# A change to a kernel

A Trainium2 kernel in Tile for eight cores. Each change is traced through the code before it is run; then its result is given, and at the end why.

## The inputs

From the reference program:

~~~python
D_MODEL = 1024
BATCH = 1
SEQ = 256
DEPTH = 2
EPS = 1e-6
HEAD_DIM = 64
ATT_HEADS = 4
ATT_WIDTH = ATT_HEADS * HEAD_DIM
DILATED_PATTERNS = ((128, 1), (512, 4), (2048, 16))
ATT_BLOCK = 128
REL_BUCKETS = 32
REL_MAX_DISTANCE = 2048
GLA_HEADS = 4
GLA_DK = 64
GLA_DV = 128
GLA_RANK = 16
GLA_TAU = 16.0
GLA_CHUNK = 64
CONV_CH = 256
CONV_WIDTH = 3
MIX_WIDTH = ATT_WIDTH + GLA_HEADS * GLA_DV + CONV_CH
SPLIT_SIZES = (ATT_WIDTH, ATT_WIDTH, ATT_WIDTH,
               GLA_HEADS * GLA_DK, GLA_HEADS * GLA_DK,
               GLA_HEADS * GLA_DV, GLA_HEADS * GLA_DV,
               GLA_RANK,
               CONV_CH, CONV_CH, CONV_CH)
IN_COLS = 3 * ATT_WIDTH + 2 * GLA_HEADS * GLA_DK + 2 * GLA_HEADS * GLA_DV + GLA_RANK + 3 * CONV_CH
FFN_DENSE = 2816
N_EXPERTS = 8
TOP_K = 2
FFN_EXPERT = 3584
N_DENSE = (DEPTH + 1) // 2
N_MOE = DEPTH // 2
kernel_name = "hybrid_dilated_gla_shortconv_moe"
_drawn_inputs = setup_float32
def setup_float32(seed: int = 0) -> dict:
    key = jax.random.key(0)
    ks = jax.random.split(key, 20)
    f32 = jnp.float32
    def nrm(k, shape, fan_in):
        return jax.random.normal(k, shape, f32) * fan_in ** -0.5
    def gain(k, shape):
        return 1.0 + 0.02 * jax.random.normal(k, shape, f32)
    return {
        "x": jax.random.normal(ks[0], (BATCH, SEQ, D_MODEL), f32),
        "w_mix_in": nrm(ks[1], (DEPTH, D_MODEL, IN_COLS), D_MODEL),
        "w_mix_out": nrm(ks[2], (DEPTH, MIX_WIDTH, D_MODEL), MIX_WIDTH),
        "g_mix": gain(ks[3], (DEPTH, D_MODEL)),
        "rel_bias": 0.2 * jax.random.normal(ks[4], (REL_BUCKETS, ATT_HEADS), f32),
        "gla_w_gate": nrm(ks[5], (DEPTH, GLA_RANK, GLA_HEADS * GLA_DK), GLA_RANK),
        "gla_b_gate": 0.1 * jax.random.normal(ks[6], (DEPTH, GLA_HEADS * GLA_DK), f32),
        "gla_g_norm": gain(ks[7], (DEPTH, GLA_DV)),
        "conv_w": nrm(ks[8], (DEPTH, CONV_WIDTH, CONV_CH), CONV_WIDTH),
        "g_ffn": gain(ks[9], (DEPTH, D_MODEL)),
        "ffn_w1": nrm(ks[10], (N_DENSE, D_MODEL, FFN_DENSE), D_MODEL),
        "ffn_w3": nrm(ks[11], (N_DENSE, D_MODEL, FFN_DENSE), D_MODEL),
        "ffn_w2": nrm(ks[12], (N_DENSE, FFN_DENSE, D_MODEL), FFN_DENSE),
        "moe_router": nrm(ks[13], (N_MOE, D_MODEL, N_EXPERTS), D_MODEL),
        "moe_w1": nrm(ks[14], (N_MOE, N_EXPERTS, D_MODEL, FFN_EXPERT), D_MODEL),
        "moe_w3": nrm(ks[15], (N_MOE, N_EXPERTS, D_MODEL, FFN_EXPERT), D_MODEL),
        "moe_w2": nrm(ks[16], (N_MOE, N_EXPERTS, FFN_EXPERT, D_MODEL), FFN_EXPERT),
        "g_final": gain(ks[17], (D_MODEL,)),
    }
def setup_float32(seed=0):
    import zlib
    import numpy as np
    out = dict(_drawn_inputs(seed))
    spreads = {}
    factors = {}
    for name, (base, spread) in spreads.items():
        noise = np.random.default_rng([zlib.crc32(name.encode()), seed]).standard_normal(out[name].shape)
        drawn = base * np.exp(spread * noise) if base else spread * noise
        out[name] = __import__('jax').numpy.asarray(drawn.astype(out[name].dtype))
    for name, factor in factors.items():
        out[name] = (out[name] * factor).astype(out[name].dtype)
    return out
def setup_inputs():
    return {k: jnp.asarray(v).astype(jnp.bfloat16) for k, v in setup_float32(0).items()}
~~~

## The kernel

This version passes the check below. Parts that the changes do not touch are left out, as marked.

~~~python
import contextlib
import math
import numpy as np
import concourse.bass as bass
from concourse import mybir
F32 = mybir.dt.float32
F16 = mybir.dt.float16
BF = mybir.dt.bfloat16
ACT = mybir.ActivationFunctionType
ALU = mybir.AluOpType
AX = mybir.AxisListType
ENG = mybir.EngineType
# ... lines 13 to 21 left out
N_MIX = 18
# ... lines 23 to 47 left out
def _tables():
    onehot = np.zeros((32, 384), np.float16)
    lnm = np.full((1, 384), -1e30, np.float32)
# ... lines 51 to 59 left out
    half = np.concatenate([np.eye(128), s < t[:, :128], s <= t % 128], axis=1).astype(np.float16)
    flip = np.eye(128, dtype=np.float32)[::-1].copy()
    return onehot, lnm, half, flip
def kernel(tc, ins, outs):
    nc = tc.nc
    V, A, P, T, S = nc.vector, nc.scalar, nc.gpsimd, nc.tensor, nc.sync
    onehot_np, lnm_np, half_np, flip_np = _tables()
    with contextlib.ExitStack() as st:
# ... lines 68 to 71 left out
        def tile(name, shape, dt=F32, bufs=1):
            return sb.tile(shape, dt, name=name, tag=name, bufs=bufs)
        def big(dt=F16):
# ... lines 75 to 77 left out
        def tmp(n=256, p=128):
            return sb.tile([128, 258], F32, name="tmp", tag="tmp", bufs=12)[0:p, 0:n]
        def ring(k):
            return mw.tile([128, 2048], BF, name="w", tag="w").rearrange("p (k f) -> p k f", k=k)
        def spare():
            return mw.tile([128, 2048], F16, name="w16", tag="w")
        def bank(dt=F32):
            return ps.tile([128, 512 if dt == F32 else 1024], dt, name="bank", tag="bank", bufs=8)
        def act(out, in_, func, bias=0.0, scale=1.0):
            return A.activation(out=out, in_=in_, func=func, bias=bias, scale=scale)
        def ts(out, in0, s1, op0, s2=None, op1=None, eng=V):
            if op1 is None:
                return eng.tensor_scalar(out=out, in0=in0, scalar1=s1, scalar2=None, op0=op0)
            return eng.tensor_scalar(out=out, in0=in0, scalar1=s1, scalar2=s2, op0=op0, op1=op1)
        def tt(out, in0, in1, op, eng=V):
            return eng.tensor_tensor(out=out, in0=in0, in1=in1, op=op)
        def stt(out, in0, scalar, in1, op0, op1, eng=V):
            return eng.scalar_tensor_tensor(out=out, in0=in0, scalar=scalar, in1=in1, op0=op0, op1=op1)
        def const(name, arr, dt, q=A):
            t = tile(name, list(arr.shape), dt)
            q.dma_start(out=t[:], in_=nc.inline_tensor(arr, name="tab_" + name)[:, :])
            return t
        def xbuf(name, shape, dt=F16):
            t = tile(name, shape, dt)
            shared.append(t[:])
            return t[:]
        shared = []
        mg = hr2 = xbuf("xa", [128, 8, 256])
        hTb = hr = xbuf("xb", [128, 8, 256])
        recv = xbuf("xc", [128, 8, 256])
        yr2 = recv[0:80]
# ... lines 109 to 114 left out
        A.preload_act_table_set("natural_log_exp_and_others")
        x_rows = big(BF).rearrange("p (t d) -> p t d", t=2)
        xin = ins["x"][0].rearrange("(t p) d -> p t d", p=128)
        for t in range(2):
            S.dma_start(out=x_rows[:, t, :], in_=xin[:, t, :])
        gm_b = tile("gm_b", [128, 8], BF)
        rb_b = tile("rb_b", [32, 1], BF)
# ... lines 122 to 130 stand in the diff
        vec2_b = tile("vec2_b", [128, 40], BF)
        vec2 = tile("vec2", [128, 40], F32)
        def small(col, n, src, p0=0, p1=128):
            vec_b_ = vec_b if 10 <= col < 20 else vec2_b
            with nc.allow_non_contiguous_dma(reason="small vectors"):
                S.dma_start(out=vec_b_[p0:p1, col : col + n], in_=src)
        ident, strict, causal = half[:, 0:128], half[:, 128:256], half[:, 256:512]
        pid = S.partition_id()
        j = S.snap(pid // 2)
        par = S.snap(pid % 2)
# ... lines 141 to 175 stand in the diff
            if gate is not None:
                tc.add_manual_dep(
                    d.ins, gate.ins.name,
                    mybir.DependencyInfo(mybir.DependencyClass.Sync, mybir.DependencyReason.DATA),
                    reason="paced load",
                )
        def moe_loads():
            while True:
                for g in range(14):
                    f = slice(256 * g, 256 * g + 256)
                    for name in ("moe_w1", "moe_w3"):
                        t = ring(8)
                        yield t, ins[name][0, 0][:, f].rearrange("(k p) f -> p k f", p=128)
                    t = ring(2)
                    yield t, ins["moe_w2"][0, 0][f, :].rearrange("(k p) f -> p k f", p=128)
# ... lines 191 to 193 left out
        def prefetch(n, gate=None):
            for _ in range(n):
                if not halves:
                    if len(units) == 42:
                        return
                    t, src = next(moe_iter)
                    units.append(t)
                    h = t.shape[1] // 2
                    halves.extend([(t[:, 0:h], src[:, 0:h]), (t[:, h:], src[:, h:])])
                load(*halves.pop(0), gate)
        V.memset(vec_b[:], 0.0)
        V.memset(vec2_b[:], 0.0)
        ones16 = tile("ones16", [128, 512], F16)
        V.memset(ones16[:], 1.0)
        eps = tile("eps", [128, 1])
        V.memset(eps[:], EPS)
        onesb = tile("onesb", [128, 128], BF)
        V.memset(onesb[:], 1.0)
        onesf = tile("onesf", [128, 128], F32)
        V.memset(onesf[:], 1.0)
        def warm(n):
            b = bank()
            for _ in range(n):
                T.matmul(b[:], lhsT=ones16[:, 0:128], rhs=ones16[:], start=True, stop=True)
# ... lines 218 to 245 stand in the diff
            A.activation(out=junk[:], in_=x_rows[:, t, :], func=ACT.Square, accum_out=ssx[:, t : t + 1])
# ... lines 247 to 252 stand in the diff
            for t in range(2):
                T.transpose(tp[:, 128 * t : 128 * t + 128], x_rows[:, t, 128 * k : 128 * k + 128], identb[:])
            if k % 2 == 0:
# ... lines 256 to 295 stand in the diff
        small(24, 8, ins["moe_router"][0])
        fw = {}
        for name in ("ffn_w1", "ffn_w3"):
            for h in range(2):
                t = mw.tile([128, 2048], BF, name="w", tag="w")[:, 0:1408].rearrange("p (k f) -> p k f", k=4)
                load(t, ins[name][0, 512 * h : 512 * h + 512, :].rearrange("(k p) f -> p k f", p=128))
                fw[name, h] = t
        fw2 = [ring(2), ring(2)]
        load(fw2[0], ins["ffn_w2"][0, 0:256, :].rearrange("(k p) f -> p k f", p=128))
        load(fw2[1][0:96, 0, :], ins["ffn_w2"][0, 256:352, :])
        prefetch(N_START)
        def gather(pairs):
            got = []
            for d, src_, pat in pairs:
                sem = sems.pop(0)
                got.append((sem, cc.remote_dma_broadcast_einops(d, src_, remote_sem=sem, repeat=pat), d))
            for sem, inc, d in got:
                cc.wait_inc(sem, inc, acquire=[d])
        def alltoall(dst, src_):
# ... lines 315 to 390 stand in the diff
            pr = tile("pr", [128, 384], F16)
            parts = ((0, 0, 256), (1, 256, 128))
            for t, c, n in parts:
                V.tensor_tensor_reduce(
                    out=lg[:, c : c + n], in0=sb_[:, c : c + n], in1=bias[:, 256 - n : 256], scale=1.0, scalar=-3e38,
# ... lines 396 to 479 stand in the diff
            after(ready)
            rr = tile("rr", [128, 258])
            def rstd(cols=True):
                rb = bank()
                T.matmul(rb[:, 0:256], lhsT=onesf[0:8, :], rhs=sall, start=True, stop=True)
                for t in range(2 if cols else 0):
                    T.matmul(
                        rb[:, 256 + t : 257 + t], lhsT=sall[:, 128 * t : 128 * t + 128], rhs=onesf[0:8, 0:1], start=True, stop=True
                    )
                n = 258 if cols else 256
                act(rr[:, 0:n], rb[:, 0:n], ACT.Ln, bias=eps[:], scale=1.0 / 1024)
# ... lines 491 to 514 stand in the diff
        pend = None
        for f, (f0, m) in enumerate(fts):
            b1, b3 = bank(), bank()
            for b, w in ((b1, "ffn_w1"), (b3, "ffn_w3")):
                for k in range(8):
                    T.matmul(
                        b[0:m, 0:256], lhsT=fw[w, k // 4][:, k % 4, f0 : f0 + m], rhs=hT[:, k, :], start=(k == 0), stop=(k == 7)
                    )
            a1, a3, s1 = tmp(), tmp(), tmp()
            tt(a1[0:m], b1[0:m, 0:256], rbc[0:m], ALU.mult)
            act(s1[0:m], a1[0:m], ACT.Exp, scale=-1.0)
            act(s1[0:m], s1[0:m], ACT.Ln, bias=1.0)
            act(s1[0:m], s1[0:m], ACT.Exp, scale=-1.0)
            if pend is not None:
                pend()
            tt(a3[0:m], b3[0:m, 0:256], rbc[0:m], ALU.mult)
            tt(a3[0:m], a3[0:m], a1[0:m], ALU.mult)
            def pend(m=m, f=f, s1=s1, a3=a3):
                tt(gT[0:m, f, :], s1[0:m], a3[0:m], ALU.mult)
        pend()
        part = big8()
        pbs = [bank() for _ in range(4)]
# ... lines 537 to 544 left out
                        start=(f == 0 and r % 2 == 0),
                        stop=(f == 2 and r % 2 == 1),
                    )
        for r in range(0, 8, 2):
            dst = part[:, r : r + 2, :].rearrange("p a b -> p (a b)")
            if r % 4 == 0:
# ... lines 551 to 569 stand in the diff
        for t in range(2):
            T.matmul(lb[:, 9 * t + 8 : 9 * t + 9], lhsT=sq[:, 128 * t : 128 * t + 128], rhs=onesb[:, 0:1], start=True, stop=True)
        tp = bank(F16)
        for t in range(2):
            T.transpose(tp[:, 128 * t : 128 * t + 128], xg[:, 128 * t : 128 * t + 128], ident)
        lp = tile("lp", [128, 18])
        V.tensor_copy(lp[:], lb[:, 0:18])
        xr = tile("xr", [128, 256], F16)
        hr_ready = act(xr[:], tp[:, 0:256], ACT.Copy)
        warm(WARM)
        gather([(la, lp[:], "R p f -> S p R f"), (hr, xr[:], "R p f -> S p R f")])
        ls = tile("ls", [128, 2, 9])
        V.tensor_reduce(
            out=ls[:].rearrange("p a b -> p (a b)"), in_=la.rearrange("p r c -> p c r"), axis=AX.X, op=ALU.add
        )
        r0 = tile("r0", [128, 2])
        act(r0[:], ls[:, :, 8], ACT.Ln, bias=eps[:], scale=1.0 / 1024)
        act(r0[:], r0[:], ACT.Exp, scale=-0.5)
# ... lines 588 to 591 left out
        bc8 = lambda ap: ap.to_broadcast([128, 2, 8])
        sel = tile("sel", [128, 2, 8])
        tt(sel[:], logit, bc8(top[:, :, 1:2]), ALU.is_ge)
        sel16 = tile("sel16", [128, 2, 8], F16)
        V.tensor_copy(sel16[:], sel[:])
        pb = bank()
# ... lines 598 to 602 left out
        stt(pos[:], pb[:, 0:16].rearrange("p (a b) -> p a b", a=2), 1.0, sel[:], ALU.add, ALU.mult)
        own = tile("own", [128, 2])
        V.tensor_copy(own[:], pos[:, :, bass.ds(vpid, 1)].rearrange("p a b -> p (a b)"))
        dif = tile("dif", [128, 2, 9])
        def weights_of_experts():
# ... lines 608 to 610 left out
            tt(dif[:, :, 0:8], logit, bc8(top[:, :, 0:1]), ALU.subtract)
            tt(dif[:, :, 8:9], top[:, :, 1:2], top[:, :, 0:1], ALU.subtract)
            tt(dif[:], dif[:], r0[:].unsqueeze(2).to_broadcast([128, 2, 9]), ALU.mult)
            act(dif[:], dif[:], ACT.Exp)
# ... lines 615 to 626 left out
        def flip_weights(sw, c, t, swT):
# ... lines 628 to 630 left out
            dst = swT[0:c, t].rearrange("p e k -> p (e k)")
# ... lines 632 to 640 left out
        def moe_pass(base, cap, weights, aside=()):
# ... lines 642 to 646 left out
            for r in range(0, 8, per):
# ... lines 648 to 658 left out
                src = b[:, 0 : n * cap].rearrange("p (a b) -> p a b", a=n)
# ... lines 660 to 663 left out
            yb = [bank() for _ in range(8 // per)]
# ... lines 665 to 687 left out
            def gate(g):
                b = bank()
                first(b, weights[3 * g])
                se = tile("se", [128, 2 * REST], F32, bufs=2)[:, 0:n]
                act(se, b[:, 0:n], ACT.Exp, scale=-1.0)
                act(se, se, ACT.Ln, bias=1.0)
                act(se, se, ACT.Exp, scale=-1.0)
                tt(se, se, b[:, 0:n], ALU.mult)
                return se
            def up_proj(g, se):
                b = bank()
                first(b, weights[3 * g + 1])
                ge = tile("ge", [128, 2 * REST], F16, bufs=3)[:, 0:n]
                tt(ge, se, b[:, 0:n], ALU.mult)
                gets.append(ge.rearrange("p (a b) -> p a b", a=2))
            for g in range(13):
                se = gate(g)
                if g == 12:
                    last = gate(13)
# ... lines 707 to 715 left out
            for i, b in enumerate(yb):
                src = b[:, 0 : per * cap].rearrange("p (a b) -> p a b", a=per)
                if i % 2 == 0:
                    V.tensor_copy(yT[:, per * i : per * i + per, :], src)
                else:
                    act(yT[:, per * i : per * i + per, :], src, ACT.Copy)
            return yT
        def rows_of(yT, c0, c, y):
            for h in range(2):
                b = bank(F16)
                for r in range(4):
                    T.transpose(b[0:c, 128 * r : 128 * r + 128], yT[:, 4 * h + r, c0 : c0 + c], ident)
                src = b[0:c, 0:512].rearrange("p (r d) -> p r d", r=4)
                if h:
# ... lines 730 to 736 stand in the diff
                )
        def add_up(b, terms, last):
            for t in range(2):
                for n, (swT, y, c) in enumerate(terms):
                    for e in range(8):
                        T.matmul(
                            b[:, 128 * t : 128 * t + 128],
                            lhsT=swT[0:c, t, e, :],
                            rhs=y[:, e, :],
# ... lines 746 to 756 stand in the diff
            T.matmul(b[:, 0:128], lhsT=onesf[:], rhs=dgf[:], start=True, stop=True)
            act(gbc[:], b[:, 0:128], ACT.Copy)
        sws = []
        def more_weights():
            weights_of_experts2()
            sws.extend(slot_weights(0, CAP, t) for t in range(2))
            if FALLBACK:
                sws.append(nc.values_load(cnt[0:1, 0:1], min_val=0, max_val=256))
        swT = big().rearrange("p (t e k) -> p t e k", t=2, e=8)
        prefetch(84, hr_ready)
# ... lines 767 to 771 left out
                5: final_gain2,
                7: lambda: flip_weights(sws[0], CAP, 0, swT),
                10: lambda: flip_weights(sws[1], CAP, 1, swT),
            }
        )
# ... lines 777 to 783 stand in the diff
            with tc.If(sws[2] > CAP):
                again = []
                for _ in range(42):
                    t, src = next(moe_iter)
                    load(t, src)
                    again.append(t)
# ... lines 790 to 794 left out
                add_up(
                    xb,
# ... lines 797 to 799 left out
        add_up(xb, [(swT, yr, CAP)], True)
        x2 = xb[:, 0:256].rearrange("p (a b) -> p a b", a=2)
        sp = tile("sp", [128, 2])
        xg2 = tile("xg2", [128, 2, 128], F16)
        for t in range(2):
            A.activation(out=junk[:, 0:128], in_=x2[:, t, :], func=ACT.Square, accum_out=sp[:, t : t + 1])
        tt(xg2[:], x2, gbc[:].unsqueeze(1).to_broadcast([128, 2, 128]), ALU.mult)
        gather([(sa, sp[:], "R p f -> S p R f"), (hr2, xg2[:].rearrange("p a b -> p (a b)"), "R p f -> S p R f")])
        s2 = tile("s2", [128, 2])
        V.tensor_reduce(out=s2[:], in_=sa.rearrange("p r c -> p c r"), axis=AX.X, op=ALU.add)
        act(s2[:], s2[:], ACT.Ln, bias=eps[:], scale=1.0 / 1024)
        act(s2[:], s2[:], ACT.Exp, scale=-0.5)
        of = big(BF).rearrange("p (t d) -> p t d", t=2)
        for t in range(2):
            for h in range(2):
                ts(
                    of[:, t, 512 * h : 512 * h + 512].rearrange("p (r d) -> p r d", r=4),
                    hr2[:, 4 * h : 4 * h + 4, 128 * t : 128 * t + 128],
                    s2[:, t : t + 1],
                    ALU.mult,
                )
                q = A if h else S
                q.dma_start(
                    out=outs[0][0, 128 * t : 128 * t + 128, 512 * h : 512 * h + 512], in_=of[:, t, 512 * h : 512 * h + 512]
                )
~~~

## The check

Each version is built for the chip and then run in the instruction-level simulator with its race detector on. The run must end, and the outputs must be finite and agree with the reference within bounds. A version can fail by a data race, a semaphore race, a deadlock, NaN or inf, wrong values, a read of memory that it has not written, or a refusal by the build. The simulator fills memory that was never written with NaN and refuses most reads of bytes that still belong to an earlier tile. Tile gives a tile its slot at its first write; tiles of one tag take their slots in the order in which the code first writes them, while other ready work may be reordered; a deadlock over slots is found when the kernel is built.

## Change 1, to the kernel above

~~~diff
--- before.py
+++ after.py
@@ -122,9 +122,13 @@
         vec_b = tile("vec_b", [128, 40], BF)
         vec = tile("vec", [128, 40], F32)
         wg = tile("wg", [128, 2, 64], BF)
+        bg_b = tile("bg_b", [128, 2], BF)
         with nc.allow_non_contiguous_dma(reason="small vectors"):
             A.dma_start(out=gm_b[:], in_=ins["g_mix"][0].rearrange("(k p) -> p k", p=128))
             half = const("half", half_np, F16)
+            A.dma_start(out=wg[64:80], in_=ins["gla_w_gate"].rearrange("l r c -> r l c"))
+            for p0 in (0, 64):
+                A.dma_start(out=bg_b[p0 : p0 + 64, :], in_=ins["gla_b_gate"].rearrange("l p -> p l"))
             onehot = const("onehot", onehot_np, F16)
             A.dma_start(out=rb_b[:], in_=ins["rel_bias"][:, :])
             lnm = const("lnm", lnm_np, F32)
@@ -141,35 +145,32 @@
         offs = {}
         vpid = V.partition_id()
         vpar = V.snap(vpid % 2, min_val=0, max_val=1)
-        def load_mix_in(l, gate=None, between=()):
+        def load_mix_in(l, gate=None):
             w = tile("wmix", [128, 8, 400], BF)
             wi = ins["w_mix_in"][l].rearrange("(k p) f -> p k f", p=128)
             for dst, even, odd, n in (
+                (320, 1344 + 128 * j, 2576 + 64 * j, 64),
+                (384, 2304, 2304, 16),
                 (0, 768 + 64 * j, 64 * j, 64),
-                (64, 2304, 2304, 16),
-                (80, 1024 + 64 * j, 256 + 64 * j, 64),
-                (144, 1792 + 128 * j, 2320 + 64 * j, 64),
-                (208, 1856 + 128 * j, 2832 + 64 * j, 64),
-                (272, 1280 + 128 * j, 512 + 64 * j, 64),
-                (336, 1344 + 128 * j, 2576 + 64 * j, 64),
+                (64, 1024 + 64 * j, 256 + 64 * j, 64),
+                (128, 1792 + 128 * j, 2320 + 64 * j, 64),
+                (192, 1856 + 128 * j, 2832 + 64 * j, 64),
+                (256, 1280 + 128 * j, 512 + 64 * j, 64),
             ):
                 if n == 16:
                     col = even
                 else:
-                    key = dst
-                    if key not in offs:
-                        offs[key] = nc.s_assert_within(S.snap(even * (1 - par) + odd * par), 0, 3024, skip_runtime_bounds_check_because="a column offset of w_mix_in for some core")
-                    col = offs[key]
+                    if dst not in offs:
+                        offs[dst] = nc.s_assert_within(S.snap(even * (1 - par) + odd * par), 0, 3024, skip_runtime_bounds_check_because="a column offset of w_mix_in for some core")
+                    col = offs[dst]
                 load(w[:, :, dst : dst + n], wi[:, :, bass.ds(col, n)], gate)
-                if dst in between:
-                    between[dst]()
             return w
         def load_mix_out(l, gate=None):
             w = tile("wout", [128, 8, 128], BF)
             src = ins["w_mix_out"][l]
             load(w[:, 0:8:2], src[256:768, :].rearrange("(r p) d -> p r d", p=128), gate)
-            load(w[0:64, 1:8:2], src[0:256, :].rearrange("(r p) d -> p r d", p=64), gate)
-            load(w[64:128, 1:8:2], src[768:1024, :].rearrange("(r p) d -> p r d", p=64), gate)
+            load(w[64:128, 1:8:2], src[0:256, :].rearrange("(r p) d -> p r d", p=64), gate)
+            load(w[0:64, 1:8:2], src[768:1024, :].rearrange("(r p) d -> p r d", p=64), gate)
             return w
         def load(dst, src, gate=None):
             d = S.dma_start(out=dst, in_=src)
@@ -218,28 +219,26 @@
         warm(8)
         identb = tile("identb", [128, 128], BF)
         V.tensor_copy(identb[:], ident)
-        rb16 = tile("rb16", [32, 1], F16)
-        V.tensor_copy(rb16[:], rb_b[:])
-        brow = bank()
-        T.matmul(brow[0:1, 0:384], lhsT=rb16[:], rhs=onehot[:], start=True, stop=True)
-        brow_s = tile("brow_s", [1, 384])
-        tt(brow_s[:], brow[0:1, 0:384], lnm[:], ALU.add)
         gm = tile("gm", [128, 8])
         V.tensor_copy(gm[:], gm_b[:])
+        bgf = tile("bgf", [128, 2])
+        V.tensor_copy(bgf[:], bg_b[:])
+        hn = tile("hn", [128, 2])
+        V.memset(hn[:, 0:1], -0.5)
+        V.memset(hn[:, 1:2], 0.0)
+        halfneg = tile("halfneg", [128, 1])
+        V.tensor_copy(halfneg[:], hn[:, bass.ds(vpar, 1)])
         bscr = nc.dram_tensor("bias_rows", [1, 384], F32)
         bh = tmp()
-        def smalls_a():
-            small(10, 2, ins["gla_b_gate"].rearrange("l p -> p l"), 0, 64)
-            S.dma_start(out=wg[64:80], in_=ins["gla_w_gate"].rearrange("l r c -> r l c"))
-        def smalls_b():
-            S.dma_start(out=bscr[:, :], in_=brow_s[:])
-            small(12, 2, ins["gla_g_norm"].rearrange("l p -> p l"))
-            small(14, 6, ins["conv_w"].rearrange("l w p -> p (l w)"), 64, 128)
-            S.dma_start(out=flip[:], in_=nc.inline_tensor(flip_np, name="tab_flip")[:, :])
-        def bias_rows():
-            S.dma_start(out=bh, in_=bass.AP(bscr, 0, [[1, 128], [1, 256]]))
+        rb16 = tile("rb16", [32, 1], F16)
+        brow_s = tile("brow_s", [1, 384])
         flip = tile("flip", [128, 128])
-        wm = [load_mix_in(0, between={80: smalls_a, 208: smalls_b, 336: bias_rows}), None]
+        def bias_row():
+            V.tensor_copy(rb16[:], rb_b[:])
+            brow = bank()
+            T.matmul(brow[0:1, 0:384], lhsT=rb16[:], rhs=onehot[:], start=True, stop=True)
+            tt(brow_s[:], brow[0:1, 0:384], lnm[:], ALU.add)
+        wm = [load_mix_in(0), None]
         junk = tile("junk", [128, 1024], BF)
         ssx = tile("ssx", [128, 2])
         for t in range(2):
@@ -247,6 +246,9 @@
         rx = tile("rx", [128, 2])
         act(rx[:], ssx[:], ACT.Ln, bias=eps[:], scale=1.0 / 1024)
         act(rx[:], rx[:], ACT.Exp, scale=-0.5)
+        dgs = [tmp(128), tmp(128)]
+        for t in range(2):
+            ts(dgs[t], ident, rx[:, t : t + 1], ALU.mult)
         hT0 = big8()
         for k in range(8):
             tp = bank(BF)
@@ -256,40 +258,41 @@
                 ts(hT0[:, k, :], tp[:, 0:256], gm[:, k : k + 1], ALU.mult)
             else:
                 act(hT0[:, k, :], tp[:, 0:256], ACT.Copy, scale=gm[:, k : k + 1])
-        xob = tile("xob", [128, 2, 128], BF)
-        V.tensor_copy(xob[:], x_rows[:, :, bass.ds(128 * vpid, 128)])
-        tpx = bank(BF)
-        for t in range(2):
-            T.transpose(tpx[:, 128 * t : 128 * t + 128], xob[:, t, :], identb[:])
+        bias_row()
         xT = tile("xT", [128, 256])
-        V.tensor_copy(xT[:], tpx[:, 0:256])
-        xTg = tile("xTg", [128, 256])
-        dgs = [tmp(128), tmp(128)]
-        for t in range(2):
-            ts(dgs[t], ident, rx[:, t : t + 1], ALU.mult)
         rbc0 = tmp()
-        wdiag = tile("wdiag", [128, 2, 3, 64], F16)
-        wg8 = tile("wg8", [128, 2, 64], F16)
+        wdiag = tile("wdiag", [64, 2, 3, 64], F16)
         bias = tile("bias", [128, 256])
+        identf = tile("identf", [128, 128])
         def rstd0():
             rb = bank()
             for t in range(2):
                 T.matmul(rb[:, 128 * t : 128 * t + 128], lhsT=onesf[:], rhs=dgs[t], start=True, stop=True)
             V.tensor_copy(rbc0, rb[:, 0:256])
+            return rbc0
+        def extra0():
             V.tensor_copy(vec[:], vec_b[:])
-            ts(wg8[64:80], wg[64:80], 8.0, ALU.mult)
-            return rbc0
-        def diag0():
             for l in range(2):
                 for i in range(3):
                     c = 14 + 3 * l + i
-                    ts(wdiag[64:128, l, i, :], half[64:128, 64:128], vec[64:128, c : c + 1], ALU.mult, eng=P)
-        def bias0():
-            diag0()
+                    ts(wdiag[:, l, i, :], half[0:64, 0:64], vec[0:64, c : c + 1], ALU.mult, eng=P)
             bflip = bank()
             T.matmul(bflip[:, 0:256], lhsT=flip[:], rhs=bh, start=True, stop=True)
             act(bias[:], bflip[:, 0:256], ACT.Copy)
+        def residual0():
+            xob = tile("xob", [128, 2, 128], BF)
+            V.tensor_copy(xob[:], x_rows[:, :, bass.ds(128 * vpid, 128)])
+            tpx = bank(BF)
+            for t in range(2):
+                T.transpose(tpx[:, 128 * t : 128 * t + 128], xob[:, t, :], identb[:])
+            V.tensor_copy(xT[:], tpx[:, 0:256])
+            V.tensor_copy(identf[:], ident)
+        S.dma_start(out=bscr[:, :], in_=brow_s[:])
+        small(12, 2, ins["gla_g_norm"].rearrange("l p -> p l"))
+        small(14, 6, ins["conv_w"].rearrange("l w p -> p (l w)"), 0, 64)
+        S.dma_start(out=flip[:], in_=nc.inline_tensor(flip_np, name="tab_flip")[:, :])
         wo = [load_mix_out(0), None]
+        S.dma_start(out=bh, in_=bass.AP(bscr, 0, [[1, 128], [1, 256]]))
         small(8, 2, ins["g_ffn"].rearrange("l p -> p l"))
         small(20, 1, ins["g_mix"][1, bass.ds(128 * pid, 128)].rearrange("(p o) -> p o", o=1))
         small(21, 1, ins["g_final"].rearrange("(p o) -> p o", o=1))
@@ -315,76 +318,95 @@
             sem = sems.pop(0)
             inc = cc.remote_dma_broadcast_einops(dst, src_, remote_sem=sem, rearrange="R p S f -> S p R f")
             cc.wait_inc(sem, inc, acquire=[dst])
+        E36 = math.exp(36.0)
+        G, C = slice(0, 64), slice(64, 128)
         def mix(l, hT, rstd, rcol, extra=None):
             w = wm[l]
-            def proj(c0, m, p0=0):
+            def proj(c0, m):
                 b = bank()
                 for k in range(8):
-                    T.matmul(b[p0 : p0 + m, 0:256], lhsT=w[:, k, c0 : c0 + m], rhs=hT[:, k, :], start=(k == 0), stop=(k == 7))
+                    T.matmul(b[0:m, 0:256], lhsT=w[:, k, c0 : c0 + m], rhs=hT[:, k, :], start=(k == 0), stop=(k == 7))
                 return b
-            def evac(out, src, scale=1.0):
-                n = out.shape[0]
-                p0 = out.start_partition()
-                stt(out, src, scale, rbc[p0 : p0 + n, :], ALU.mult, ALU.mult)
-            G = slice(0, 64)
-            C = slice(64, 128)
-            bg = vec[G, 10 + l : 11 + l]
-            up = tile("up", [128, 258], F16)
-            P.memset(up[C, 0:2], 0.0)
+            def blocks(c0):
+                b = bank()
+                for t in range(2):
+                    for k in range(8):
+                        T.matmul(
+                            b[64 * t : 64 * t + 64, 0:128],
+                            lhsT=w[:, k, c0 : c0 + 64],
+                            rhs=hT[:, k, 128 * t : 128 * t + 128],
+                            start=(k == 0),
+                            stop=(k == 7),
+                        )
+                return b
+            up = tile("up", [64, 258], F16)
+            P.memset(up[:, 0:2], 0.0)
             if l:
                 rbc = rstd()
-            pq = proj(0, 80)
+            pv = proj(320, 80)
             if not l:
                 rbc = rstd()
-            qa = tile("qa", [80, 256], F16)
-            evac(qa[:], pq[0:80, 0:256], scale=0.125)
-            pk = proj(80, 64)
+            pvs = tile("pvs", [80, 256], F16)
+            stt(pvs[:], pv[0:80, 0:256], 1.0, rbc[0:80], ALU.mult, ALU.mult)
+            rb2 = tmp(128)
+            V.tensor_copy(rb2[G], rbc[G, 0:128])
+            V.tensor_copy(rb2[C], rbc[C, 128:256])
+            pq = blocks(0)
+            qa = tile("qa", [128, 128], F16)
+            stt(qa[:], pq[:, 0:128], 0.125, rb2, ALU.mult, ALU.mult)
             zb = bank()
-            T.matmul(zb[G, 0:256], lhsT=wg8[64:80, l, :], rhs=qa[64:80, :], start=True, stop=True)
-            az, ez, lz, mz, cum, dd = (tmp() for _ in range(6))
-            act(az[G], zb[G, 0:256], ACT.Abs, bias=bg)
-            act(ez[G], az[G], ACT.Exp, scale=-1.0)
-            act(lz[G], ez[G], ACT.Ln, bias=1.0)
-            ka = tile("ka", [64, 256], F16)
-            evac(ka[:], pk[G, 0:256])
-            ts(mz[G], zb[G, 0:256], bg, ALU.add, 0.0, ALU.min)
-            pc = proj(144, 128)
+            for t, p in ((0, G), (1, C)):
+                T.matmul(zb[p, 0:128], lhsT=wg[64:80, l, :], rhs=pvs[64:80, 128 * t : 128 * t + 128], start=True, stop=True)
+            az, mz, cum, dd = (tmp(128) for _ in range(4))
+            bg = bgf[:, l : l + 1]
+            act(az, zb[:, 0:128], ACT.Abs, bias=bg)
+            act(az, az, ACT.Exp, scale=-1.0)
+            act(az, az, ACT.Ln, bias=1.0)
+            pk = blocks(64)
+            ts(mz, zb[:, 0:128], bg, ALU.add, 0.0, ALU.min)
+            ka = tile("ka", [128, 128], F16)
+            stt(ka[:], pk[:, 0:128], 1.0, rb2, ALU.mult, ALU.mult)
+            kd = tile("kd", [128, 128], F16)
+            V.tensor_copy(kd[C], ka[G])
+            pc = proj(128, 128)
             sb_ = bank()
-            T.matmul(sb_[:, 0:256], lhsT=qa[G, 128:256], rhs=ka[:, 0:256], start=True, stop=True)
-            T.matmul(sb_[:, 256:384], lhsT=qa[G, 0:128], rhs=ka[:, 0:128], start=True, stop=True)
-            c_sb = tile("c_sb", [128, 256], F32)
-            evac(c_sb[:], pc[:, 0:256])
+            T.matmul(sb_[:, 0:128], lhsT=qa[C], rhs=kd[C], start=True, stop=True)
+            T.matmul(sb_[:, 128:256], lhsT=qa[C], rhs=ka[C], start=True, stop=True)
+            T.matmul(sb_[:, 256:384], lhsT=qa[G], rhs=ka[G], start=True, stop=True)
             vb = []
             for t in range(2):
                 b = bank()
                 for k in range(8):
                     T.matmul(
-                        b[:, 0:128], lhsT=hT[:, k, 128 * t : 128 * t + 128], rhs=w[:, k, 272:400], start=(k == 0), stop=(k == 7)
+                        b[:, 0:128], lhsT=hT[:, k, 128 * t : 128 * t + 128], rhs=w[:, k, 256:384], start=(k == 0), stop=(k == 7)
                     )
                 vb.append(b)
+            V.tensor_tensor_scan(out=cum, data0=mz, data1=az, initial=0.0, op0=ALU.add, op1=ALU.subtract)
+            ts(dd, cum, cum[:, 63:64], ALU.subtract, -576.0, ALU.max)
+            rd = tile("rd", [128, 1])
+            ts(rd[G], cum[G, 127:128], 1.0 / 16, ALU.mult)
+            ek, eq, ex, kt, qt = (tmp(128) for _ in range(5))
+            act(ek, dd, ACT.Exp, scale=-1.0 / 16)
+            act(eq, dd, ACT.Exp, scale=1.0 / 16)
+            act(ex[G], cum[G], ACT.Exp, scale=-1.0 / 16, bias=rd[G])
+            act(ex[C], cum[C], ACT.Exp, scale=1.0 / 16)
+            c_sb = tile("c_sb", [128, 256], F32)
+            stt(c_sb[:], pc[:, 0:256], 1.0, rbc, ALU.mult, ALU.mult)
+            stt(kt, ek, 1.0 / E36, ka[:], ALU.max, ALU.mult)
+            stt(qt, eq, E36, qa[:], ALU.min, ALU.mult)
+            kl = tile("kl", [128, 128], F16)
+            ql = tile("ql", [128, 128], F16)
+            tt(kl[C], ka[G], ex[G], ALU.mult)
+            tt(ql[C], qa[C], ex[C], ALU.mult)
+            ab = bank()
+            T.matmul(ab[:, 0:128], lhsT=kt[G], rhs=qt[G], start=True, stop=True)
+            T.matmul(ab[:, 128:256], lhsT=kt[C], rhs=qt[C], start=True, stop=True)
+            T.matmul(ab[:, 256:384], lhsT=kl[C], rhs=ql[C], start=True, stop=True)
             if extra is not None:
                 extra()
-            pv = proj(336, 64, 64)
-            warm(4)
-            V.tensor_tensor_scan(out=cum[G], data0=mz[G], data1=lz[G], initial=0.0, op0=ALU.add, op1=ALU.subtract)
-            e2 = tmp()
-            act(e2, c_sb[:], ACT.Exp, scale=-1.0)
-            act(e2, e2, ACT.Ln, bias=1.0)
-            act(e2, e2, ACT.Exp, scale=-1.0)
-            mid = cum[G, 63:256:128]
-            tt(
-                dd[G].rearrange("p (b t) -> p b t", b=2),
-                cum[G].rearrange("p (b t) -> p b t", b=2),
-                mid.unsqueeze(2).to_broadcast([64, 2, 128]),
-                ALU.subtract,
-            )
-            rd = tile("rd", [128, 1])
-            ts(dd[G], dd[G], -576.0, ALU.max, 576.0, ALU.min)
-            tt(rd[G], cum[G, 191:192], cum[G, 63:64], ALU.subtract)
-            eq, ek, kt, qt = (tmp() for _ in range(4))
-            act(ek[G], dd[G], ACT.Exp, scale=-1.0 / 16)
-            act(eq[G], dd[G], ACT.Exp, scale=1.0 / 16)
-            act(rd[G], rd[G], ACT.Exp, scale=1.0 / 16)
+            v_sb = tile("v_sb", [128, 2, 128], F16)
+            for t in range(2):
+                act(v_sb[:, t, :], vb[t][:, 0:128], ACT.Copy, scale=rcol()[:, t : t + 1])
             lg = tile("lg", [128, 384])
             mx = tile("mx", [128, 2])
             sm = tile("sm", [128, 2])
@@ -396,84 +418,79 @@
                     op0=ALU.add, op1=ALU.max, accum_out=mx[:, t : t + 1],
                 )
             ts(mx[:], mx[:], -1.0, ALU.mult)
-            cv = tmp()
-            evac(cv[C], pv[C, 0:256])
-            tt(up[C, 2:258], c_sb[0:64, :], c_sb[64:128, :], ALU.mult)
-            tt(kt[G], ka[:], ek[G], ALU.mult)
-            tt(qt[G], qa[G], eq[G], ALU.mult)
-            kl = tile("kl", [128, 128])
-            ts(kl[G], kt[G, 0:128], rd[G, 0:1], ALU.mult)
+            at = tile("at", [128, 384], F16)
+            tt(at[:, 0:256], ab[:, 0:256], causal, ALU.mult)
+            act(at[:, 256:384], ab[:, 256:384], ACT.Copy)
+            ob = bank()
+            T.matmul(ob[:, 0:128], lhsT=v_sb[:, 0, 0:128], rhs=at[:, 0:128], start=True, stop=True)
+            T.matmul(ob[:, 128:256], lhsT=v_sb[:, 1, 0:128], rhs=at[:, 128:256], start=True, stop=False)
+            T.matmul(ob[:, 128:256], lhsT=v_sb[:, 0, 0:128], rhs=at[:, 256:384], start=False, stop=True)
             for t, c, n in parts:
                 A.activation(
                     out=pr[:, c : c + n], in_=lg[:, c : c + n], func=ACT.Exp, bias=mx[:, t : t + 1], accum_out=sm[:, t : t + 1]
                 )
-            v_sb = tile("v_sb", [128, 2, 128], F16)
-            for t in range(2):
-                act(v_sb[:, t, :], vb[t][:, 0:128], ACT.Copy, scale=rcol()[:, t : t + 1])
-            yb = bank()
-            for i in range(3):
-                T.matmul(yb[C, 0:256], lhsT=wdiag[C, l, i, :], rhs=up[C, i : i + 256], start=(i == 0), stop=(i == 2))
-            ab = bank()
-            for o, lh, q in ((0, kt[G, 0:128], 0), (128, kt[G, 128:256], 128), (256, kl[G], 128)):
-                T.matmul(ab[:, o : o + 128], lhsT=lh, rhs=qt[G, q : q + 128], start=True, stop=True)
+            osq = tile("osq", [128, 256], BF)
+            act(osq[:], ob[:, 0:256], ACT.Square)
+            sqb = bank()
+            T.matmul(sqb[:, 0:256], lhsT=onesb[:], rhs=osq[:], start=True, stop=True)
             V.reciprocal(out=sm[:], in_=sm[:])
             for t, c, n in parts:
                 ts(pr[:, c : c + n], pr[:, c : c + n], sm[:, t : t + 1], ALU.mult)
-            at = tile("at", [128, 384], F16)
-            tt(at[:, 0:256], ab[:, 0:256], causal, ALU.mult)
-            act(at[:, 256:384], ab[:, 256:384], ACT.Copy)
             ptb = bank(F16)
             for i in range(3):
                 T.transpose(ptb[:, 128 * i : 128 * i + 128], pr[:, 128 * i : 128 * i + 128], ident)
-            ob = bank()
-            T.matmul(ob[:, 0:128], lhsT=v_sb[:, 0, 0:128], rhs=at[:, 0:128], start=True, stop=True)
-            T.matmul(ob[:, 128:256], lhsT=v_sb[:, 1, 0:128], rhs=at[:, 128:256], start=True, stop=False)
-            T.matmul(ob[:, 128:256], lhsT=v_sb[:, 0, 0:128], rhs=at[:, 256:384], start=False, stop=True)
+            tt(up[:, 2:258], c_sb[G], c_sb[C], ALU.mult)
+            yb = bank()
+            for i in range(3):
+                T.matmul(yb[G, 0:256], lhsT=wdiag[:, l, i, :], rhs=up[:, i : i + 256], start=(i == 0), stop=(i == 2))
+            e2 = tmp()
+            act(e2, c_sb[:], ACT.Exp, scale=-1.0)
+            act(e2, e2, ACT.Ln, bias=1.0)
+            act(e2, e2, ACT.Exp, scale=-1.0)
             pt = tile("pt", [128, 384], F16)
             V.tensor_copy(pt[:], ptb[:, 0:384])
-            osq = tile("osq", [128, 256], BF)
-            act(osq[:], ob[:, 0:256], ACT.Square)
             oa = bank()
-            T.matmul(oa[G, 0:128], lhsT=v_sb[:, 0, 0:64], rhs=pt[:, 256:384], start=True, stop=True)
-            T.matmul(oa[G, 128:256], lhsT=v_sb[:, 0, 0:64], rhs=pt[:, 0:128], start=True, stop=False)
-            T.matmul(oa[G, 128:256], lhsT=v_sb[:, 1, 0:64], rhs=pt[:, 128:256], start=False, stop=True)
-            sqb = bank()
-            T.matmul(sqb[:, 0:256], lhsT=onesb[:], rhs=osq[:], start=True, stop=True)
-            both = tile("both", [128, 2, 256], F16)
-            tt(both[C, 1], yb[C, 0:256], cv[C, :], ALU.mult)
-            if l == 0:
+            T.matmul(oa[C, 0:128], lhsT=v_sb[:, 0, 0:64], rhs=pt[:, 256:384], start=True, stop=True)
+            T.matmul(oa[C, 128:256], lhsT=v_sb[:, 0, 0:64], rhs=pt[:, 0:128], start=True, stop=False)
+            T.matmul(oa[C, 128:256], lhsT=v_sb[:, 1, 0:64], rhs=pt[:, 128:256], start=False, stop=True)
+            sg, rg = tmp(), tmp()
+            both = tile("both", [128, 2, 256])
+            stt(sg, c_sb[:], vec[:, 12 + l : 13 + l], e2, ALU.mult, ALU.mult)
+            tt(both[G, 1], yb[G, 0:256], pvs[G, :], ALU.mult)
+            tt(both[:, 0], ob[:, 0:256], sg, ALU.mult)
+            act(both[C, 1], oa[C, 0:256], ACT.Copy)
+            act(rg, sqb[:, 0:256], ACT.Ln, bias=eps[:], scale=1.0 / 128)
+            act(rg, rg, ACT.Exp, scale=halfneg[:])
+            own_ = tmp()
+            V.tensor_copy(own_, both[:, bass.ds(vpar, 1), :].rearrange("p a t -> p (a t)"))
+            if not l:
                 V.tensor_copy(vec2[:], vec2_b[:])
-                pre_g(8)
-            sg, og, rg = tmp(), tmp(), tmp()
-            stt(sg, c_sb[:], vec[:, 12 + l : 13 + l], e2, ALU.mult, ALU.mult)
-            act(both[G, 1], oa[G, 0:256], ACT.Copy)
-            tt(og, ob[:, 0:256], sg, ALU.mult)
-            act(rg, sqb[:, 0:256], ACT.Ln, bias=eps[:], scale=1.0 / 128)
-            act(rg, rg, ACT.Exp, scale=-0.5)
-            tt(both[:, 0], og, rg, ALU.mult)
+                residual0()
             mixed = tile("mixed", [128, 256], F16)
-            ready = V.tensor_copy(mixed[:], both[:, bass.ds(vpar, 1), :].rearrange("p a t -> p (a t)"))
+            ready = tt(mixed[:], own_, rg, ALU.mult)
             warm(9)
             return mixed, ready
+        def residual(b, t=slice(0, 256)):
+            T.matmul(b, lhsT=identf[:], rhs=xT[:, t], start=True, stop=False)
         def outproj(l, mixed, ready, n):
+            b = bank()
+            residual(b[:, 0:256])
             gather([(mg, mixed[:], "R p f -> S p R f")])
             prefetch(n, ready)
-            b = bank()
             for k in range(8):
-                T.matmul(b[:, 0:256], lhsT=wo[l][:, k, :], rhs=mg[:, k, :], start=(k == 0), stop=(k == 7))
+                T.matmul(b[:, 0:256], lhsT=wo[l][:, k, :], rhs=mg[:, k, :], start=False, stop=(k == 7))
             return b
-        def share_h(b, after):
+        def share_h(b, gcol, after):
             xg = tile("xg", [128, 256], F16)
-            gcol = share_h.g
             warm(3)
-            stt(xg[:], b[:, 0:256], vec2[:, gcol : gcol + 1], xTg[:], ALU.mult, ALU.add)
-            tt(xT[:], xT[:], b[:, 0:256], ALU.add)
+            ts(xg[:], b[:, 0:256], vec2[:, gcol : gcol + 1], ALU.mult)
             sq = tile("sq", [128, 256], BF)
-            act(sq[:], xT[:], ACT.Square)
+            act(sq[:], b[:, 0:256], ACT.Square)
             sb1 = bank()
             T.matmul(sb1[0:1, 0:256], lhsT=onesb[:, 0:1], rhs=sq[:], start=True, stop=True)
             srow = tile("srow", [1, 256])
             ready = V.tensor_copy(srow[:], sb1[0:1, 0:256])
+            V.tensor_copy(xT[:], b[:, 0:256])
             warm(5)
             hT = hTb
             gather([(hT, xg[:], "R p f -> S p R f"), (sall, srow[:], "R p f -> S (R p) f")])
@@ -491,24 +508,21 @@
                 act(rr[:, 0:n], rr[:, 0:n], ACT.Exp, scale=-0.5)
                 return rr[:, 0:256]
             return hT, rstd, (lambda: rr[:, 256:258])
-        def pre_g(gcol):
-            ts(xTg[:], xT[:], vec2[:, gcol : gcol + 1], ALU.mult)
-            share_h.g = gcol
         def combine(part, n, ready):
             warm(10)
             alltoall(recv, part)
             prefetch(n, ready)
             b = bank()
+            residual(b[:, 0:256])
             for k in range(8):
-                T.matmul(b[:, 0:256], lhsT=ident, rhs=recv[:, k, :], start=(k == 0), stop=(k == 7))
+                T.matmul(b[:, 0:256], lhsT=ident, rhs=recv[:, k, :], start=False, stop=(k == 7))
             return b
         def after_mix0(ready):
             wm[1] = load_mix_in(1, ready)
             wo[1] = load_mix_out(1, ready)
             prefetch(N_FFN, ready)
-        mixed, ready = mix(0, hT0, rstd0, lambda: rx, extra=bias0)
-        hT, rstd, rcol = share_h(outproj(0, mixed, ready, 3), after_mix0)
-        pre_g(20)
+        mixed, ready = mix(0, hT0, rstd0, lambda: rx, extra=extra0)
+        hT, rstd, rcol = share_h(outproj(0, mixed, ready, 3), 8, after_mix0)
         gT = tile("gT", [128, 3, 256], F16)
         rbc = rstd(False)
         fts = ((0, 128), (128, 128), (256, 96))
@@ -551,19 +565,18 @@
                 ready = V.tensor_copy(dst, pbs[r // 2][:])
             else:
                 act(dst, pbs[r // 2][:], ACT.Copy)
-        hT, rstd, rcol = share_h(combine(part, 3, ready), lambda ready: prefetch(N_MIX, ready))
+        hT, rstd, rcol = share_h(combine(part, 3, ready), 20, lambda ready: prefetch(N_MIX, ready))
         mixed, ready = mix(1, hT, rstd, rcol)
-        pre_g(9)
         wrg = tile("wrg", [128, 8])
         ts(wrg[:], vec2[:, 24:32], vec2[:, 9:10], ALU.mult)
         iota = tile("iota", [128, 256])
         P.iota(iota[:], pattern=[[1, 256]], base=1, channel_multiplier=0, allow_small_or_imprecise_dtypes=True)
         b = outproj(1, mixed, ready, 3)
-        tt(xT[:], xT[:], b[:, 0:256], ALU.add)
         xg = tile("xg", [128, 256], F16)
-        stt(xg[:], b[:, 0:256], vec2[:, 9:10], xTg[:], ALU.mult, ALU.add)
+        V.tensor_copy(xT[:], b[:, 0:256])
+        act(xg[:], b[:, 0:256], ACT.Copy, scale=vec2[:, 9:10])
         sq = tile("sq", [128, 256], BF)
-        act(sq[:], xT[:], ACT.Square)
+        act(sq[:], b[:, 0:256], ACT.Square)
         lb = bank()
         for t in range(2):
             T.matmul(lb[:, 9 * t : 9 * t + 8], lhsT=xT[:, 128 * t : 128 * t + 128], rhs=wrg[:], start=True, stop=True)
@@ -730,7 +743,7 @@
                     act(y[:, 4:8], src, ACT.Copy)
                 else:
                     V.tensor_copy(y[:, 0:4], src)
-        def residual(b):
+        def residual_rows(b):
             for t in range(2):
                 T.matmul(
                     b[:, 128 * t : 128 * t + 128], lhsT=xT[:, 128 * t : 128 * t + 128], rhs=identf[:], start=(t == 0), stop=False
@@ -746,11 +759,9 @@
                             start=False,
                             stop=(last and t == 1 and n == len(terms) - 1 and e == 7),
                         )
-        identf = tile("identf", [128, 128])
         gbc = tile("gbc", [128, 128])
         dgf = tile("dgf", [128, 128])
         def final_gain():
-            V.tensor_copy(identf[:], ident)
             ts(dgf[:], ident, vec2[:, 21:22], ALU.mult)
         def final_gain2():
             b = bank()
@@ -777,7 +788,7 @@
         ys = tile("ys", [CAP, 8, 128], F16)
         rows_of(yT, 0, CAP, ys[:])
         xb = bank()
-        residual(xb)
+        residual_rows(xb)
         warm(5)
         alltoall(yr, ys[:])
         if FALLBACK:
~~~

### Trace

1. The diff, hunk by hunk.
 - Constants: adds `bg_b` [128,2] BF and moves the `wg[64:80]` DMA to the A queue.
 - `load_mix_in`: new column layout, with conv/GLA-v at 320 and the gate rank at 384; `between` is removed. `load_mix_out` swaps the halves of its odd rows.
 - Setup: adds `bgf`, `hn`, `halfneg`; the bias row moves into `bias_row()`.
 - `dgs` moves ahead of the transposes. `wdiag` and conv_w move to partitions 0..63. `extra0` and `residual0` replace `bias0`, and `identf` is created early.
 - `mix`: q and k are blocked by time over partition halves G and C; gate, decay and score matmuls are rewritten (banks `pq`, `pk`, `zb`, `sb_`, `ab`).
 - End of `mix`: `both` becomes F32, and normalisation follows the parity selection.
 - `outproj`, `combine`, `share_h`: the residual enters PSUM through `identf`; `xTg` and `pre_g` go.
 - Tail: `residual` becomes `residual_rows`; the late `identf` goes.

2. Column layout. `pv = proj(320, 80)` covers 320..399: 64 columns at 1344+128j (even) or 2576+64j (odd), then 16 gate columns from 2304. `pc = proj(128, 128)` takes 1792/1856, formerly at 144. `vb` reads 256:384, which is 1280 then 1344, formerly 272:400. The pieces 0, 64, 128, 192, 256, 320, 384+16 fill 400 exactly. This closes.

3. Are the new small tensors written before use? `bg_b` is filled for p0 = 0 and 64, so all 128 rows; `bgf` copies it. `wg` is written only at 64:80 and read only there. It is BF against F16 `pvs`, the same mixture as `fw` (BF) with `hT` (F16). The old 0.125 on the gate rows and `wg8`'s factor 8 vanish together. `vec` columns 10..11 are no longer read. `vec` is filled in `extra0`, before `wdiag` and `sg` read it. This closes.

4. Bias row. `bias_row()` writes `brow_s`, then `S.dma_start(out=bscr[:, :], in_=brow_s[:])`, then `bh` is read from `bscr`. The last element read is 127+255 = 382, inside 384. The write precedes the read in the code and both name `bscr`, so Tile has the dependency to track. `flip` is loaded before `bflip`.

5. Gate arithmetic. `mz` is min(z,0), `az` ends as ln(1+exp(-|z|)), and the scan gives state + mz - az per block, starting at 0 in each partition half. `dd` is cum minus cum at 63. `ek` cannot pass exp(36); `max(ek, 1/E36)` and `min(eq, E36)` replace the upper clamp. Across blocks, key weight exp((cum127-cum_k)/16) times query weight exp(cum_q/16) equals the former product. Exponents there are at most zero, so F16 `kl` and `ql` do not overflow. On odd cores `halfneg` is 0 and `rg` is exp(0) = 1. The values close.

6. Output rows. Odd cores give conv in `both[G, 1]` and attention in `both[C, 1]`. `load_mix_out` puts src[768:1024] in rows 0..63 and src[0:256] in 64..127. These match.

7. Residual in PSUM. `residual0` writes `xT` and `identf` in `mix(0)`, before `outproj(0)`. `residual` starts the group over all 256 columns with K=128, and the eight following matmuls use start=False. `share_h` copies `b` back to `xT`, and the tail does so after `outproj(1)`. `residual_rows` keeps its own name. This closes.

8. Slots of `tmp`, 12. First writes: `dgs` two, `bh`, `rbc0`, `rb2`, `az`, `mz`, `cum`, `dd`, `ek`, `eq`, `ex` make 12. `kt` and `qt` need the `dgs` slots, read in `rstd0`. `e2` needs a freed slot; `bh`, read by `bflip` in `extra0`, is one. `sg` needs a freed slot; `rbc0`, whose last reader is `c_sb`, is one. `rg` and `own_` need two more; `rb2` and `az` have had their last readers by then. All those readers come earlier. No cycle.

9. Banks, 8. In `mix(0)`: first `pv`, `rb`, `pq`, `zb`, `pk`, `pc`, `sb_`, `vb0`; then `vb1`, `ab`, `bflip`, `ob`, `sqb`, `ptb`, `yb`, `oa`, `tpx` and the bank of `warm(9)` each take a bank already released. Each earlier bank's readers precede the reuse. No slot deadlock.

10. Do the two accumulation groups in `blocks` damage each other? t=0 writes partitions 0..63 and t=1 writes 64..127, K=128 in both. The Trainium skill's PSUM page limits first_mm clearing to the written quadrants, and allows different column tiles in one bank. `zb` uses row position 64 for both halves. This closes.

11. Score bank `sb_`, in issue order:
 `T.matmul(sb_[:, 128:256], lhsT=qa[C], rhs=ka[C], ...)`
 `T.matmul(sb_[:, 256:384], lhsT=qa[G], rhs=ka[G], ...)`.
 Each has K=64 and M=128. The first occupies array rows 64..127, the second rows 0..63. Both write all four quadrants of the same 2 KiB bank, at bytes 512..1023 and 1024..1535. Does anything separate them? Once `ka` and `qa` exist, both are ready, and no wait lies between consecutive PE instructions. The Trainium skill's "TensorE: Matmul & The Clock Gate" says matmuls on distinct row groups run concurrently, starting about 4 ns apart; completion in program order does not stop that overlap. Its "PSUM — Partial Sum Buffer" says different row tiles may not access one bank at the same time, that software must synchronise them, and that such writes raise PSUM_COLLISION. Disjoint columns do not help.

12. Does Tile insert the missing order? It serializes same-bank accesses of two different engines, but two TensorE instructions get only queue order, and row tiles are the named exception. The earlier code used `qa[G]` for both score matmuls, so a single row tile wrote that bank.

13. The same occurs in `ab`: columns 0:128 come from `kt[G]`, then 128:256 from `kt[C]`. The F32 operands change the number of passes but not the row tiles. The third, `kl[C]`, shares row tile 64 with the second. The earlier `kt[G]`/`kl[G]` all sat in row tile 0. In `yb`, `wdiag` and `up` both start at partition 0, so that bank is uniform.

14. Other operands. `kd[C]` from `ka[G]` and `kl[C]` from `ka[G]`, `ex[G]` shift only the output; their inputs share a quadrant. `tt(up[:, 2:258], c_sb[G], c_sb[C], ...)` is the two-quadrant form, for which Tile makes the later Vector instructions that can hang with it wait. `both` adds 1 KiB per partition while `xTg` returns 1 KiB; growth is small.

15. Weighing. Arithmetic, writers and slots close. What stays open is unsynchronised PE writes from two row tiles into one bank, met first at `sb_` in `mix(0)` and again at `ab`. Nothing printed orders them. The remaining doubt is whether the simulator models concurrency between row tiles; if it does not, the numbers agree. The forecast is a PSUM bank conflict reported as a data race.

Verdict before the run: it fails with a data race (chance of passing: 40 in 100).

### Result

The version failed with a data race.

~~~text
concourse.bass_interp.WorkerRaceCondition: Worker process crashed during simulation: 1 (exit code 1), 2 (exit code 1), 3 (exit code 1), 4 (exit code 1), 5 (exit code 1), 6 (exit code 1), 7 (exit code 1), 8 (exit code 1)
Worker 1 raised bass_rust.PsumBankConflict: PSUM bank conflict (core 0): PE WRITE(bank_345) and the earlier PE WRITE(bank_345) both use PSUM bank 2, partitions 0-31, and nothing orders them: the earlier instruction is PE instruction #156 and engine PE is only synchronized with PE instructions through #136. PSUM collision: two Tensor Engine matmuls from different row tiles (stationary operands at SBUF partitions 64 and 0, tiling mode 64x128) write the same PSUM bank quadrant (partitions 0-127 and 0-127) without ordering. The PE array runs different row tiles of one tiling mode concurrently; on  [cut]
Prior Instruction I-347 :  PE Matmult out=[dt.float32@bank_345_set+128:[[512, 128], [1, 128]]] in=[dt.float16@ka_332_set+8192:[[128, 64], [1, 128]], dt.float16@qa_302_set+8192:[[128, 64], [1, 128]]] start_tensor_calc=True stop_tensor_calc=True tile_size=(64, 128) tile_position=(64, 0) ldweights=False  layer=timed_kernel
Current Instruction I-348 :  PE Matmult out=[dt.float32@bank_345_set+256:[[512, 128], [1, 128]]] in=[dt.float16@ka_332_set:[[128, 64], [1, 128]], dt.float16@qa_302_set:[[128, 64], [1, 128]]] start_tensor_calc=True stop_tensor_calc=True tile_size=(64, 128) tile_position=(0, 0) ldweights=False  layer=timed_kernel
Prior Instruction Traceback:
File "kernel.py", line 524, in kernel
mixed, ready = mix(0, hT0, rstd0, lambda: rx, extra=extra0)
File "kernel.py", line 374, in mix
T.matmul(sb_[:, 128:256], lhsT=qa[C], rhs=ka[C], start=True, stop=True)
~~~

## Trying a fix

Step 11 found it: instructions #156's and I-348's pair is `qa[C]`/`ka[C]` (I-347, row tile 64) and `qa[G]`/`ka[G]` (row tile 0), both in `bank_345`, PSUM bank 2. Step 13 names the same slip in `ab`. Each G product needs its own bank.

~~~diff
--- before.py
+++ after.py
@@ -373,5 +373,6 @@
             T.matmul(sb_[:, 0:128], lhsT=qa[C], rhs=kd[C], start=True, stop=True)
             T.matmul(sb_[:, 128:256], lhsT=qa[C], rhs=ka[C], start=True, stop=True)
-            T.matmul(sb_[:, 256:384], lhsT=qa[G], rhs=ka[G], start=True, stop=True)
+            sc0 = bank()
+            T.matmul(sc0[:, 256:384], lhsT=qa[G], rhs=ka[G], start=True, stop=True)
             vb = []
             for t in range(2):
@@ -400,5 +401,6 @@
             tt(ql[C], qa[C], ex[C], ALU.mult)
             ab = bank()
-            T.matmul(ab[:, 0:128], lhsT=kt[G], rhs=qt[G], start=True, stop=True)
+            ab0 = bank()
+            T.matmul(ab0[:, 0:128], lhsT=kt[G], rhs=qt[G], start=True, stop=True)
             T.matmul(ab[:, 128:256], lhsT=kt[C], rhs=qt[C], start=True, stop=True)
             T.matmul(ab[:, 256:384], lhsT=kl[C], rhs=ql[C], start=True, stop=True)
@@ -415,10 +417,11 @@
             for t, c, n in parts:
                 V.tensor_tensor_reduce(
-                    out=lg[:, c : c + n], in0=sb_[:, c : c + n], in1=bias[:, 256 - n : 256], scale=1.0, scalar=-3e38,
+                    out=lg[:, c : c + n], in0=(sb_, sc0)[t][:, c : c + n], in1=bias[:, 256 - n : 256], scale=1.0, scalar=-3e38,
                     op0=ALU.add, op1=ALU.max, accum_out=mx[:, t : t + 1],
                 )
             ts(mx[:], mx[:], -1.0, ALU.mult)
             at = tile("at", [128, 384], F16)
-            tt(at[:, 0:256], ab[:, 0:256], causal, ALU.mult)
+            tt(at[:, 0:128], ab0[:, 0:128], causal[:, 0:128], ALU.mult)
+            tt(at[:, 128:256], ab[:, 128:256], causal[:, 128:256], ALU.mult)
             act(at[:, 256:384], ab[:, 256:384], ACT.Copy)
             ob = bank()
~~~

Each score bank now has one row tile: `sb_` and `ab` 64, `sc0` and `ab0` 0. Readers keep their columns. When `bflip` is written, `sb_`, `sc0`, both `vb`, `ab`, `ab0` and `bflip` need seven of eight banks, and the older ones have readers that wait for nothing later, so no deadlock is expected. SBUF does not grow. The remaining risk is a wrong value or a race behind the first fault, since the run stopped early in `mix(0)`. Chance of passing: 82 in 100.

The patched version passed the check.

The run bears out the cause: with the `G` products in `sc0` and `ab0`, the race is gone and no second fault shows. The patch cures the fault and keeps the blocked layout, and it puts no wait between the row tiles. It takes two more bank allocations in each `mix`, so bank slots are reused sooner, and it splits one mask multiply in two. The `ab` split was not tested alone, and the patched version was not run on a chip.

## Why change 1 failed

The deciding rule is the one that step 11 takes from the PSUM page: different row tiles may not write one bank quadrant at the same time, and software must keep them apart. Queue order does not do that. Before the change, both score matmuls read `qa[G]`, and `kt[G]` and `kl[G]` fed `ab`, so one row tile wrote each bank.

A chip would go wrong too: that page reports a collision error for such writes at four or more columns, and these write 128.

The trace in hindsight. The forecast was right, and for the real cause. Step 11 decided it by naming the two matmuls of `sb_` that the message prints; step 12 added that Tile leaves TensorE pairs from different row tiles in queue order only. The second fault, in `ab` (step 13), is confirmed by no run of its own, but the patched version splits that bank too. The doubt in step 15, whether the check catches this concurrency, is settled: the race detector reports the two writes because nothing orders them. A slot deadlock is found when the kernel is built, and this version reached the simulator, so the freedom from slot deadlock in steps 8 and 9 is borne out.

To carry over. When a change moves matmul operands onto different partition halves, list for each PSUM bank the start partitions of all the stationary operands that write it, and the quadrants that each writes. Two different row tiles of one tiling mode that write one quadrant of a bank need a wait or an explicit drain between them, or separate banks, even when their columns are disjoint.
